# A change to a kernel

A Trainium2 kernel in raw Bass. Each change is traced through the code before it is run; then its result is given, and at the end why.

## The inputs

From the reference program:

~~~python
D_MODEL = 1024
BATCH = 1
SEQ = 2048
DEPTH = 1
CHUNK = 64
Q_BLOCK = 128
MLA_HEADS = 8
QK_NOPE_DIM = 64
QK_ROPE_DIM = 32
V_HEAD_DIM = 64
Q_LORA_RANK = 256
KV_LORA_RANK = 128
ROPE_THETA = 10000.0
ATTN_WIDTH = MLA_HEADS * V_HEAD_DIM
CONV_GROUPS = 8
CONV_DIM = D_MODEL // 2
CONV_WIDTH = 3
MIX_WIDTH = ATTN_WIDTH + CONV_DIM
IN_SIZES = (Q_LORA_RANK, KV_LORA_RANK, QK_ROPE_DIM, CONV_DIM, CONV_DIM, CONV_DIM)
IN_COLS = sum(IN_SIZES)
IN_OFFSETS = tuple(int(v) for v in np.cumsum(IN_SIZES)[:-1])
N_GROUPS = 4
EXPERTS_PER_GROUP = 8
N_EXPERTS = N_GROUPS * EXPERTS_PER_GROUP
TOP_K = 2
D_EXPERT = 256
DISPATCH_BLOCK = 128
N_MOD = 6
RMS_EPS = 1e-6
NEG_INF = -1e30
kernel_name = 'hymba_mla_shortconv_hmoe_adaln_block'
~~~

The reference program's inputs, by name, type and shape:

~~~text
x: float32 [1, 2048, 1024]
c: float32 [1, 1024]
positions: int32 [1, 2048]
w_ada: float32 [1, 1024, 6144]
b_ada: float32 [1, 6144]
norm1_g: float32 [1, 1024]
w_in: float32 [1, 1024, 1952]
q_norm_g: float32 [1, 256]
kv_norm_g: float32 [1, 128]
w_uq: float32 [1, 256, 768]
w_uk: float32 [1, 128, 512]
w_uv: float32 [1, 128, 512]
conv_w: float32 [1, 3, 512]
conv_b: float32 [1, 512]
attn_out_g: float32 [1, 512]
conv_out_g: float32 [1, 512]
w_out: float32 [1, 1024, 1024]
norm2_g: float32 [1, 1024]
w_router_group: float32 [1, 1024, 4]
b_router_group: float32 [1, 4]
w_router_expert: float32 [1, 1024, 32]
b_router_expert: float32 [1, 32]
w_exp_gate: float32 [1, 32, 1024, 256]
w_exp_up: float32 [1, 32, 1024, 256]
w_exp_down: float32 [1, 32, 256, 1024]
final_g: float32 [1024]
~~~

## The kernel

This version passes the check below. Parts that the changes do not touch are left out, as marked.

~~~python
import math
from contextlib import ExitStack
import numpy as np
import concourse.bass as bass
from concourse import mybir
P = 128
F32 = mybir.dt.float32
F32R = mybir.dt.float32r
BF16 = mybir.dt.bfloat16
I32 = mybir.dt.int32
ALU = mybir.AluOpType
ACT = mybir.ActivationFunctionType
# ... lines 13 to 15 left out
S = 2048
NT = S // P
# ... lines 18 to 21 left out
NOPE = 64
ROPE = 32
QKD = NOPE + ROPE
# ... lines 25 to 39 left out
ROUNDS = -(-S // CAP)
# ... lines 41 to 43 left out
SM = 1.0 / math.sqrt(QKD)
C_ID, C_ONE, C_TRI, C_FOLD = 0, 128, 256, 384
# ... lines 46 to 59 left out
def constants():
    c = np.zeros((P, C_ALL), np.float32)
    c[:, C_ID:C_ID + P] = np.eye(P)
# ... lines 63 to 77 left out
    c[:, C_DUMP:C_DUMP + NEXP] = S + np.arange(P)[:, None] + np.arange(NEXP) % 2 * CAP
# ... lines 79 to 83 left out
class Steps:
    def __init__(self, eng, sem):
        self.eng, self.sem, self.count, self.last = eng, sem, {}, None
        self.it, self.per, self.base = None, {}, {}
    def __call__(self, ins, sem=None):
        sem = sem or self.sem
# ... lines 90 to 92 left out
    def wait(self):
        if self.last is not None:
            n = self.count[self.last.name]
            self.eng.wait_ge(self.last, n if self.it is None else self.it * self.per[self.last.name] + n)
    def enter(self, it, per):
        self.it, self.per, self.base, self.last = it, {s.name: n for s, n in per.items()}, dict(self.count), None
    def leave(self, trips):
        self.wait()
# ... lines 101 to 114 left out
SLICES = 4 + 3 * NCH
# ... lines 116 to 131 left out
def project(nc, T, st):
    with ExitStack() as ctx:
        sb = lambda name, shape, dt=F32: ctx.enter_context(nc.sbuf_tensor(name, shape, dt))
        sem = lambda name: st["done_sems"].append(ctx.enter_context(nc.semaphore(name))) or st["done_sems"][-1]
        cst, cols, modc, csil, g1row, g2row, fgrow, cs, qn, kvn, KR, mix_dram, mod_dram = (st[k] for k in (
            "cst", "cols", "modc", "csil", "g1row", "g2row", "fgrow", "cs", "qn", "kvn", "KR", "mix_dram", "mod_dram"))
# ... lines 138 to 155 left out
        posi, turns = KR[:].bitcast(I32), t3
# ... lines 157 to 180 left out
        def slice_made(S):
            return made(S // SLICES, SLICE_USER[S % SLICES])
# ... lines 183 to 190 left out
        def loaded(S):
            return 16 * sum(3 if s % SLICES == KR_SLICE else 1 for s in range(S % 2, S + 1, 2))
        @block.sync
        def _(sp):
# ... lines 195 to 201 left out
            def load_slice(S):
                j, col = S % 2, SLICE_COL[S % SLICES]
                if S >= 2:
                    sp.wait_ge(wlo_done, S - 1)
                if col is not None:
                    sp.dma_start(wraw[:, j], w_in[:, :, col:col + P]).then_inc(ld_w[j], 16)
                else:
                    h = ROPE // 2
                    sp.dma_start(wraw[:, j, :, 0:NOPE + ROPE], w_in[:, :, KR_COL - NOPE:KR_COL + ROPE]).then_inc(ld_w[j], 16)
                    sp.dma_start(wraw[:, j, :, QKD:QKD + h], w_in[:, :, KR_COL + h:KR_COL + ROPE]).then_inc(ld_w[j], 16)
                    sp.dma_start(wraw[:, j, :, QKD + h:P], w_in[:, :, KR_COL:KR_COL + h]).then_inc(ld_w[j], 16)
# ... lines 213 to 232 left out
            sp.dma_start(wuq[:, :, 0:HEADS * QKD], q).then_inc(ld_up, 16)
            sp.dma_start(wuq[:, :, HEADS * QKD:], q[:, :, 0:QKD]).then_inc(ld_up, 16)
            for w, name, more in ((wuk, "w_uk", 1), (wuv, "w_uv", 2)):
                src = T[name].rearrange("l p n -> p (l n)")
                sp.dma_start(w[:, 0:HEADS * NOPE], src).then_inc(ld_up, 16)
                sp.dma_start(w[:, HEADS * NOPE:], src[:, 0:more * NOPE]).then_inc(ld_up, 16)
# ... lines 239 to 272 left out
        def _(pe):
            ones = cst[:, C_ONE:C_ONE + P]
            def turn(n, k):
                if n * KD + k >= 4:
                    pe.wait_ge(hf_done, n * KD + k - 3)
                for q in range(GT):
                    ins = pe.transpose(bank[:, k % 4, q * P:(q + 1) * P], xt[:, q, k * P:(k + 1) * P],
                                       cst[:, C_ID:C_ID + P])
# ... lines 281 to 285 left out
            def product(n, s):
                S = n * SLICES + s
                out = half_of(n, SLICE_USER[s])
                pe.wait_ge(wlo_done, S + 1)
                free_half(n, SLICE_USER[s])
                for k in range(KD):
                    if s == 0:
                        pe.wait_ge(lo_done, n * KD + k + 1)
                    for j, (w, h) in enumerate(((whi, hhi), (whi, hlo), (wlo, hhi))):
                        ins = pe.matmul(out, w[:, S % 3, k], h[:, n % 2, k], start=k == 0 and j == 0,
# ... lines 296 to 309 left out
            pe.transpose(bank[:, 7, 0:R_ALL], prow[0:R_ALL, :], cst[0:R_ALL, C_ID:C_ID + R_ALL]
# ... lines 311 to 334 left out
        def _(ve):
            V = Steps(ve, dve_step)
            def split_slice(S):
                if S < NG * SLICES:
                    ve.wait_ge(whi_done, S + 1)
                    V(ve.tensor_tensor(wlo[:, S % 3], wraw[:, S % 2], whi[:, S % 3].bitcast(F32), ALU.subtract), wlo_done)
            def angles(n):
# ... lines 342 to 344 left out
                V.wait()
                V(ve.tensor_copy(posf, posi[:, at(n)]))
                V.wait()
                V(ve.tensor_scalar(posf, posf, cst[:, C_FREQ:C_FREQ + 1], None, ALU.mult))
                V.wait()
                V(ve.tensor_scalar(turn, posf, 1 / TWO_PI, cst[:, C_TURN:C_TURN + 1], ALU.mult, ALU.add))
                V.wait()
                V(ve.tensor_scalar(turn, turn, ROUND, ROUND, ALU.add, ALU.subtract))
                for part in (PI_1, PI_2, PI_3, PI_4):
                    V.wait()
                    V(ve.scalar_tensor_tensor(posf, turn, -part, posf, ALU.mult, ALU.add))
                V.wait()
                V(ve.tensor_scalar(posf, posf, cst[:, C_PHASE:C_PHASE + 1], PI_IN, ALU.add, ALU.min))
                V.wait()
                V(ve.tensor_scalar(posf, posf, -PI_IN, None, ALU.max), angle_ready)
            def signs(n):
                ve.wait_ge(sines_done, n + 1)
                V(ve.tensor_scalar(cs[:, at(n)], cs[:, at(n)], cst[:, C_SIGN:C_SIGN + 1], None, ALU.mult))
                V.wait()
                V(ve.memset(cs[0:64, at(n)], 1.0))
            def x_means(n):
                if n < NG:
                    ve.wait_ge(x_squared, GT * (n + 1))
                    V.wait()
                    V(ve.tensor_scalar(sr[:], ss[:], 1 / D, EPS, ALU.mult, ALU.add))
                    V.wait()
# ... lines 371 to 376 left out
            def rest(n, k):
                if n < NG:
                    ve.wait_ge(hi_done, n * KD + k + 1)
                    V(ve.tensor_tensor(hlo[:, n % 2, k], hf[:, k % 2], hhi[:, n % 2, k].bitcast(F32), ALU.subtract), lo_done)
            def inverse(n, user, j, width):
                ve.wait_ge(product_done, made(n, user))
                V.wait()
                V(ve.tensor_scalar(rq[:, j], half_of(n, user), 1 / width, EPS, ALU.mult, ALU.add), dve_read)
                V.wait()
                V(ve.reciprocal(rq[:, j], rq[:, j]), inverse_ready)
            def gate_in(n, g):
                ve.wait_ge(product_done, made(n, f"c{g}"))
                ve.wait_ge(*read_by(n, f"u{g}"))
                V.wait()
                V(ve.tensor_copy(z[:, 0:TAPS - 1], halo[:, g]))
                V(ve.tensor_tensor(z[:, TAPS - 1:], half_of(n, f"c{g}"), uc[:], ALU.mult), dve_read)
                V.wait()
# ... lines 394 to 396 left out
                for i in (1, 0):
                    V.wait()
                    V(ve.scalar_tensor_tensor(t3[:], z[:, i:i + 512], tap(i), t3[:], ALU.mult, ALU.add))
            def gate_out(n, g):
# ... lines 401 to 403 left out
                V.wait()
                V(ve.tensor_tensor(conv[:, g % 2], half_of(n, f"b{g}"), t3[:], ALU.mult), conv_done)
            def late_half(h, j):
# ... lines 407 to 410 left out
                for k in range(j * KD // 2, (j + 1) * KD // 2):
                    V.wait()
# ... lines 413 to 421 left out
            for j in range(2):
                a, w = acc[:, j, 0:D], wada[j]
                ve.wait_ge(ld_wada[j], 16)
                V.wait()
                V(ve.tensor_scalar(a, w[:, 0:D], csil[:, 0:1], None, ALU.mult))
                for k in range(1, KD):
                    V.wait()
# ... lines 429 to 433 left out
            V.wait()
            V(ve.tensor_tensor(modc[:, 0:16], bank[:, 6, 0:16], cols[:, 0:16], ALU.add))
            V.wait()
# ... lines 437 to 439 left out
            for k in range(KD):
                rest(0, k)
                if k == 3:
                    split_slice(1)
            for n in range(NG):
                for s in range(SLICES):
# ... lines 446 to 456 left out
                    if s == 3:
# ... lines 458 to 461 left out
                        V.wait()
# ... lines 463 to 473 left out
                    if s == 6:
                        ve.wait_ge(product_done, made(n, "fold"))
                        V(ve.tensor_copy(KR[64:128, at(n)], half_of(n, "fold")[64:128]), dve_read)
# ... lines 477 to 480 left out
                    if 0 <= s - TURN_AFTER - 1 < KD:
                        rest(n + 1, s - TURN_AFTER - 1)
# ... lines 483 to 485 left out
        def _(act):
            A = Steps(act, silu_done)
            def split_slice(S):
                if S < NG * SLICES:
                    act.wait_ge(ld_w[S % 2], loaded(S))
                    if S >= 3:
                        act.wait_ge(product_done, slice_made(S - 3))
                    A(act.activation(whi[:, S % 3], wraw[:, S % 2], ACT.Copy), whi_done)
            def squares(n, tiles):
                if n < NG:
# ... lines 496 to 498 left out
                    for q in tiles:
                        A.wait()
# ... lines 501 to 505 left out
            def copy_in(n, k):
                if n < NG:
# ... lines 508 to 514 left out
                    A.wait()
# ... lines 516 to 525 left out
                A(act.activation(rq[:, j], rq[:, j], ACT.Sqrt), scale_ready)
            def copy_u(n, g):
                act.wait_ge(product_done, made(n, f"u{g}"))
                act.wait_ge(product_done, made(n, "sumq"))
                if n or g:
                    act.wait_ge(*read_by(n if g else n - 1, f"c{g - 1 if g else NCH - 1}"))
                A(act.activation(uc[:], half_of(n, f"u{g}"), ACT.Copy), act_read)
            act.wait_ge(ld_small, 16 * 11)
            A(act.activation(csil[:], ccol, ACT.Silu), silu_done)
            act.wait_ge(cols_turned, 1)
            squares(0, range(GT))
            root_x(0)
            split_slice(0)
            split_slice(1)
            act.wait_ge(mod_ready, 1)
            for k in range(KD):
                copy_in(0, k)
            for n in range(NG):
                for s in range(SLICES):
                    split_slice(n * SLICES + s + 2)
                    if s == 0:
                        evacuate(n, "q0", qn[:, 0, at(n)], 0)
                    if s == 1:
                        squares(n + 1, (0, 1))
                        evacuate(n, "q1", qn[:, 1, at(n)], 1)
                    if s == 2:
                        act.wait_ge(angle_ready, n + 1)
                        A(act.activation(cs[:, at(n)], cs[:, at(n)], ACT.Sin), sines_done)
                        squares(n + 1, (2, 3))
                        evacuate(n, "kv", kvn[:, at(n)], 2)
                    if s == 3:
                        root_x(n + 1)
                    if s in (4, 7, 10, 13):
                        copy_u(n, (s - 4) // 3)
                    if s == 5:
                        root(n, 0)
                    if s == 6:
                        root(n, 1)
                    if 0 <= s - TURN_AFTER - 1 < KD:
                        copy_in(n + 1, s - TURN_AFTER - 1)
GQ = 4
GROUPS = NT // GQ
STEP_OF = [(g, kt) for g in range(GROUPS) for kt in range(GQ * (g + 1))]
STEPS_HEAD = len(STEP_OF)
CHUNK_OF = [(i, n) for i in range(NT) for n in range(i // GQ + 1)]
assert len(CHUNK_OF) == STEPS_HEAD
AHEAD = 20
LEAD = 1
TILE_END = [CHUNK_OF.index((i, i // GQ)) for i in range(NT)]
SPREAD = [TILE_END[GQ * (g + 1) - 1] + 2 - AHEAD for g in range(GROUPS)]
SPREAD_AT = {m % STEPS_HEAD: (g, m < 0) for g, m in enumerate(SPREAD)}
MAXIMA_AHEAD = sum(c < AHEAD for c in TILE_END)
GROUPS_AHEAD = sum(m < 0 for m in SPREAD)
PART_AT = {2 + 3 * c: c for c in range(8)}
KEYS_AFTER, QUERIES_SPLIT_AFTER, QUERIES_REST_AFTER = 1, 2, 3
V_PARTS = NT // 4
V_AT = [(1, STEPS_HEAD - NT + 4 * (v + 1)) if v < V_PARTS - 1 else (0, 1) for v in range(V_PARTS)]
V_EARLY = V_PARTS - 1
V_EARLY_AFTER, V_EARLY_BANK = (1, 2, 5), (0, 1, 4)
DIVIDE_AT = {m: (g, r) for g, steps in ((GROUPS - 1, (6, 7, 8, 10)), (0, (12, 13, 14, 16)),
                                        (1, (18, 19, 20, 22)), (2, (28, 29, 30, 31)))
             for r, m in enumerate(steps)}
def attend(nc, T, st):
    with ExitStack() as ctx:
        sb = lambda name, shape, dt=F32: ctx.enter_context(nc.sbuf_tensor(name, shape, dt))
        sem = lambda name: ctx.enter_context(nc.semaphore(name))
        cst, cols, cs, qn, kvn, KR, mix_dram = (st[k] for k in (
            "cst", "cols", "cs", "qn", "kvn", "KR", "mix_dram"))
        Qhi, Qlo = sb("Qhi", [P, 2, S], F32R), sb("Qlo", [P, 2, S], F32R)
        Khi, Klo = sb("Khi", [P, 2, S], F32R), sb("Klo", [P, 2, S], F32R)
        VV = sb("VV", [P, NT, 4, VD])
        probs = sb("probs", [P, 4 * 512])
        qf, turned_q = sb("qf", [P, 2, 512]), sb("turned_q", [P, 512])
        diag, onesr = sb("diag", [P, 2, 512], F32R), sb("onesr", [P, P], F32R)
        rs, on = sb("rs", [VD, 512]), sb("on", [VD, 2, 512])
        raw = sb("raw", [P, 2, 512])
        wuq, wuk, wuv = (st[k] for k in ("wuq", "wuk", "wuv"))
        wq, wk = sb("wq", [P, 2, KQ, P]), sb("wk", [P, 2, NOPE])
# ... lines 604 to 611 stand in the diff
        khi_done, qf_ready, qhi_done, qlo_done = (sem(n) for n in ("khi_done", "qf_ready", "qhi_done", "qlo_done"))
        plain_done, plain_read, max_ready, diag_ready, spread_done, neg_copied = (sem(n) for n in (
            "plain_done", "plain_read", "max_ready", "diag_ready", "spread_done", "neg_copied"))
        scores_done, out_done, out_free, divided = (sem(n) for n in (
            "scores_done", "out_done", "out_free", "divided"))
        stored = [sem("on_stored0"), sem("on_stored1")]
        dve_step, passed_pool = sem("dve_step2"), st["passed_pool"]
        block = ctx.enter_context(nc.Block())
        def key_cols(i, n):
            return min(512, (i + 1) * P - n * 512)
        def first_tile(g, kt):
            return max(kt - GQ * g, 0)
        def step_of(ap, m):
            if m == STEPS_HEAD - 1:
                return ap[:, 3 * 512:3 * 512 + P]
            return ap[:, m % 3 * 512 + first_tile(*STEP_OF[m]) * P:(m % 3 + 1) * 512]
        def chunk_at(m):
            return (m + AHEAD) % STEPS_HEAD, m + AHEAD >= STEPS_HEAD
        def maxima_before(m):
            return sum(chunk_at(k)[0] in TILE_END for k in range(m))
        @block.sync
        def _(sp):
            for k in range(2):
                sp.dma_start(qf[QKD:QKD + 1 + GQ, k], T["consts"][QKD:QKD + 1 + GQ, C_ROWS + k * 512:C_ROWS + (k + 1) * 512]
                             ).then_inc(ld_rows, 16)
            sp.sem_inc(stored[0], 16)
            sp.sem_inc(out_done, 1)
            sp.sem_inc(divided, 2)
            for s in st["done_sems"]:
                sp.sem_clear(s)
            with sp.Fori(0, HEADS // 2) as hp:
                for b in range(2):
                    for g in range(GROUPS):
                        sp.wait_ge(divided, hp * 2 * GROUPS + (b * GROUPS + g + 4))
                        sp.dma_start(mix_dram[VD * b:VD * (b + 1), bass.ds(hp, 1), g * 512:(g + 1) * 512],
                                     on[:, (g + 1) % 2:(g + 1) % 2 + 1]).then_inc(stored[(g + 1) % 2], 16)
            sp.wait_ge(stored[0], 16 * (HEADS * GROUPS // 2 + 1))
            sp.wait_ge(stored[1], 16 * HEADS * GROUPS // 2)
        @block.tensor
        def _(pe):
            def make(c, b):
                n = c // 2
                if c % 2 == 0:
                    ins = pe.matmul(made[0:NOPE], wk[:, b], kvn[:, n * 512:(n + 1) * 512], start=True, stop=True)
                else:
                    for k in range(KQ):
                        ins = pe.matmul(made, wq[:, b, k], qn[:, k, n * 512:(n + 1) * 512],
                                        start=k == 0, stop=k == KQ - 1)
                ins.then_inc(made_done, 1)
            def make_values(v, pair, out=made):
                for j in range(4):
                    t = v * 4 + j
                    ins = pe.matmul(out[:, j * P:(j + 1) * P], kvn[:, t * P:(t + 1) * P],
                                    wuv[:, bass.ds(pair * 2 * VD, 2 * VD)], start=True, stop=True)
                ins.then_inc(vmade_done, 1)
            def plain_scores(chunk, b, seq):
                i, n = CHUNK_OF[chunk]
                w = key_cols(i, n)
                if not (isinstance(seq, int) and seq < 2):
                    pe.wait_ge(plain_read, seq - 1)
                pe.matmul(plain[:, chunk % 2, 0:w], Qhi[0:QKD, b, i * P:(i + 1) * P],
                          Khi[0:QKD, b, n * 512:n * 512 + w], start=True, stop=True).then_inc(plain_done, 1)
            def spread_maxima(g, head):
                pe.wait_ge(diag_ready, head * NT + GQ * (g + 1))
                if not (isinstance(head, int) and g == 0):
                    pe.wait_ge(neg_copied, head * GROUPS + g)
                pe.matmul(spread, onesr[:], diag[:, g % 2], start=True, stop=True).then_inc(spread_done, 1)
            pe.wait_ge(weights_ready, 1)
            for n in range(4):
                pe.matmul(bank[0:NOPE, n], wk[:, 0], kvn[:, n * 512:(n + 1) * 512], start=True, stop=True
                          ).then_inc(made_done, 1)
            for n in range(4):
                for k in range(KQ):
                    ins = pe.matmul(bank[:, 4 + n], wq[:, 0, k], qn[:, k, n * 512:(n + 1) * 512],
                                    start=k == 0, stop=k == KQ - 1)
                ins.then_inc(made_done, 1)
# ... lines 688 to 699 stand in the diff
                j = first_tile(g, kt)
                out = scores[:, m % 2, j * P:512]
                q = slice(g * 512 + j * P, (g + 1) * 512)
                k = slice(kt * P, (kt + 1) * P)
                if kt == 0:
                    pe.wait_ge(neg_copied, head * GROUPS + (g + 1))
                if not (isinstance(head, int) and m < 2):
# ... lines 707 to 717 stand in the diff
            for m in range(LEAD):
                score(m, 0, 0)
            with pe.Fori(0, HEADS // 2) as hp:
                for b in range(2):
                    head = hp * 2 + b
                    nxt = hp * 2 + (b + 1)
                    def value(m):
                        g, kt = STEP_OF[m]
                        pe.wait_ge(exp_done, hp * 2 * STEPS_HEAD + (b * STEPS_HEAD + m + 1))
                        if kt == 0:
                            pe.wait_ge(out_free, head * GROUPS + g)
                        if b == 0 and m == 0:
                            pe.wait_ge(v_copied, hp * V_PARTS + V_EARLY)
                        if b == 0 and (g, kt) == (GROUPS - 1, 4 * V_EARLY):
                            pe.wait_ge(v_copied, hp * V_PARTS + V_PARTS)
                        j = first_tile(g, kt)
                        out = outp[:, g % 2, j * P:512]
                        last = kt == GQ * (g + 1) - 1
                        ins = pe.matmul(out, VV[:, kt, 2 * b:2 * b + 2].rearrange("p c d -> p (c d)"),
                                        step_of(probs, m), start=kt == 0, stop=last)
                        if last:
                            ins.then_inc(out_done, 1)
                    for m in range(STEPS_HEAD):
                        if m + LEAD < STEPS_HEAD:
                            score(m + LEAD, b, head)
                        else:
                            score(m + LEAD - STEPS_HEAD, 1 - b, nxt)
                        chunk, ahead = chunk_at(m)
                        i, n = CHUNK_OF[chunk]
                        if i % GQ == 0 and n == 0:
                            pe.wait_ge(qlo_done, (nxt if ahead else head) * 4 + (i // GQ + 1))
                        plain_scores(chunk, 1 - b if ahead else b, hp * 2 * STEPS_HEAD + (b * STEPS_HEAD + AHEAD + m))
                        if m in PART_AT:
                            c = PART_AT[m]
                            if c == 0:
# ... lines 753 to 759 stand in the diff
                                    pe.wait_ge(made_dve, nxt * 8)
                            else:
                                pe.wait_ge(made_dve, nxt * 8 + c)
                            make(c, 1 - b)
                        if (b, m) in V_AT:
                            v = V_AT.index((b, m))
                            if v == 0:
                                pe.wait_ge(made_dve, nxt * 8 + 8)
                            else:
                                pe.wait_ge(v_copied, hp * V_PARTS + (v if b == 0 else V_PARTS + v))
                            make_values(v, hp + b)
                        value(m)
                        if m in SPREAD_AT:
                            g, ahead = SPREAD_AT[m]
                            spread_maxima(g, nxt if ahead else head)
        @block.vector
        def _(ve):
            W = Steps(ve, dve_step)
            def weights(b, head):
                h = ROPE // 2
                at = head * QKD
                W(ve.tensor_copy(wq[:, b, :, 0:QKD], wuq[:, :, bass.ds(at, QKD)]))
                W(ve.tensor_copy(wq[:, b, :, QKD:QKD + h], wuq[:, :, bass.ds(at + (NOPE + h), h)]))
                W(ve.tensor_copy(wq[:, b, :, QKD + h:P], wuq[:, :, bass.ds(at + NOPE, h)]))
                W(ve.tensor_copy(wk[:, b], wuk[:, bass.ds(head * NOPE, NOPE)]), weights_ready)
            def part(c, b, head):
                n = c // 2
                at = slice(n * 512, (n + 1) * 512)
                if c % 2 == 0:
                    ve.wait_ge(khi_done, head * 4 + (n + 1))
                    W(ve.tensor_tensor(Klo[0:NOPE, b, at], made[0:NOPE], Khi[0:NOPE, b, at].bitcast(F32),
                                       ALU.subtract), made_dve)
                else:
                    ve.wait_ge(made_done, head * 8 + (c + 1))
                    ve.wait_ge(qlo_done, head * 4 + max(n - 1, 0))
                    W.wait()
                    W(ve.tensor_tensor(qf[0:QKD, n % 2], made[0:QKD], cs[0:QKD, at], ALU.mult))
                    W(ve.tensor_tensor(turned_q[NOPE:QKD], made[QKD:P], cs[QKD:P, at], ALU.mult), made_dve)
                    W.wait()
                    W(ve.tensor_tensor(qf[NOPE:QKD, n % 2], qf[NOPE:QKD, n % 2], turned_q[NOPE:QKD], ALU.add),
                      qf_ready)
            def maximum(chunk, seq):
                i, n = CHUNK_OF[chunk]
                last = chunk == TILE_END[i]
                w = key_cols(i, n)
                ve.wait_ge(plain_done, seq + 1)
                if last:
                    W(ve.memset(plain[0:64, chunk % 2, w - 64:w], -BIG))
                    W.wait()
                W(ve.tensor_reduce(cmax[:, i % 2, n:n + 1], plain[:, chunk % 2, 0:w], AX.X, ALU.max), plain_read)
                if last:
                    W.wait()
                    W(ve.tensor_reduce(nmax[:, i:i + 1], cmax[:, i % 2, 0:n + 1], AX.X, ALU.max, negate=True),
                      max_ready)
            def divide(r, g, head):
                if r == 0:
                    ve.wait_ge(out_free, head * GROUPS + (g + 2))
                    W.wait()
                W(ve.reciprocal(rs[:, r * P:(r + 1) * P], raw[VD:P, g % 2, r * P:(r + 1) * P]))
                if r == 3:
                    p = (g + 1) % 2
# ... lines 821 to 828 stand in the diff
                W(ve.tensor_tensor(Klo[0:NOPE, 0, at], bank[0:NOPE, n], Khi[0:NOPE, 0, at].bitcast(F32),
                                   ALU.subtract), made_dve)
            for n in range(4):
                at = slice(n * 512, (n + 1) * 512)
                ve.wait_ge(made_done, 4 + n + 1)
                ve.wait_ge(qlo_done, max(n - 1, 0))
                W.wait()
                W(ve.tensor_tensor(qf[0:QKD, n % 2], bank[0:QKD, 4 + n], cs[0:QKD, at], ALU.mult))
                W(ve.tensor_tensor(turned_q[NOPE:QKD], bank[QKD:P, 4 + n], cs[QKD:P, at], ALU.mult), made_dve)
# ... lines 838 to 852 stand in the diff
                W.enter(hp, {dve_step: 2 * (3 + 4 + NT + GROUPS * 4), weights_ready: 2, made_dve: 16, qf_ready: 8,
                             plain_read: 2 * STEPS_HEAD, max_ready: 2 * NT, divided: 2 * GROUPS})
                for b in range(2):
                    for m in range(STEPS_HEAD):
                        g, kt = STEP_OF[m]
                        maximum(chunk_at(m)[0], hp * 2 * STEPS_HEAD + (b * STEPS_HEAD + AHEAD + m))
                        if m == 0:
                            W.wait()
                            weights(1 - b, hp * 2 + (b + 1))
                        if PART_AT.get(m - KEYS_AFTER, 1) % 2 == 0:
                            part(PART_AT[m - KEYS_AFTER], 1 - b, hp * 2 + (b + 1))
                        if PART_AT.get(m, 0) % 2:
                            part(PART_AT[m], 1 - b, hp * 2 + (b + 1))
                        if m in DIVIDE_AT:
                            d, r = DIVIDE_AT[m]
                            divide(r, d, hp * 2 + (b - 1 if d == GROUPS - 1 else b))
                    if b == 0:
                        W.wait()
                W.leave(HEADS // 2)
            for r in range(4):
                divide(r, GROUPS - 1, HEADS - 1)
        @block.scalar
        def _(act):
            A = Steps(act, exp_done)
            def part(c, b, head):
                n = c // 2
                at = slice(n * 512, (n + 1) * 512)
                if c % 2 == 0:
                    act.wait_ge(made_done, head * 8 + (c + 1))
                    A(act.activation(Khi[0:NOPE, b, at], made[0:NOPE], ACT.Copy), khi_done)
                else:
                    act.wait_ge(qf_ready, head * 4 + (n + 1))
                    A(act.activation(Qhi[0:QKD, b, at], qf[0:QKD, n % 2], ACT.Copy), qhi_done)
            def copy_values(v, pair, src=made):
                act.wait_ge(vmade_done, pair * V_PARTS + (v + 1))
                A(act.activation(VV[:, v * 4:(v + 1) * 4, 0::2],
                                 src.rearrange("p (t c d) -> p t c d", c=2, d=VD), ACT.Copy), v_copied)
            def copy_maxima(g, b, head):
                act.wait_ge(spread_done, head * GROUPS + (g + 1))
                A(act.activation(Qhi[QKD:QKD + 1, b, g * 512:(g + 1) * 512], spread[QKD:QKD + 1], ACT.Copy),
                  neg_copied)
            def copy_out(g, head):
                act.wait_ge(out_done, head * GROUPS + (g + 2))
                act.wait_ge(divided, head * GROUPS + (g + 2))
                A(act.activation(raw[:, g % 2], outp[:, g % 2], ACT.Copy), out_free)
            below = slice(QKD, QKD + 1 + GQ)
            def rope(b):
                A(act.activation(Khi[NOPE:QKD, b], KR[NOPE:QKD], ACT.Copy), rope_ready)
            def mask_rows(b, g):
                for k, parts in enumerate((Khi, Qhi)):
                    A(act.activation(parts[below, b, g * 512:(g + 1) * 512], qf[below, k], ACT.Copy), rows_act)
            rope(0)
            for n in range(4):
                at = slice(n * 512, (n + 1) * 512)
                act.wait_ge(made_done, n + 1)
                A(act.activation(Khi[0:NOPE, 0, at], bank[0:NOPE, n], ACT.Copy), khi_done)
            act.wait_ge(ld_rows, 32)
            for n in range(4):
                part(2 * n + 1, 0, 0)
                if n < V_EARLY:
                    copy_values(n, 0, bank[:, V_EARLY_BANK[n]])
                mask_rows(0, n)
            rope(1)
            for g in range(GROUPS_AHEAD):
                copy_maxima(g, 0, 0)
            for n in range(4):
                mask_rows(1, n)
            act.wait_ge(out_set, 1)
            with act.Fori(0, HEADS // 2) as hp:
                for b in range(2):
                    for m in range(STEPS_HEAD):
                        g, kt = STEP_OF[m]
                        j = first_tile(g, kt)
                        act.wait_ge(scores_done, hp * 2 * STEPS_HEAD + (b * STEPS_HEAD + m + 1))
                        A(act.activation(step_of(probs, m), scores[:, m % 2, j * P:512], ACT.Exp), exp_done)
                        if kt == 0:
                            copy_out((g - 1) % GROUPS, hp * 2 + (b if g else b - 1))
                        if PART_AT.get(m - KEYS_AFTER, 1) % 2 == 0:
                            part(PART_AT[m - KEYS_AFTER], 1 - b, hp * 2 + (b + 1))
                        if PART_AT.get(m - QUERIES_SPLIT_AFTER, 0) % 2:
                            part(PART_AT[m - QUERIES_SPLIT_AFTER], 1 - b, hp * 2 + (b + 1))
                        if (b, m - 1) in V_AT:
                            copy_values(V_AT.index((b, m - 1)), hp + b)
                        if m - 1 in SPREAD_AT:
                            g, ahead = SPREAD_AT[m - 1]
                            copy_maxima(g, 1 - b if ahead else b, hp * 2 + (b + ahead))
            copy_out(GROUPS - 1, HEADS - 1)
        @block.gpsimd
        def _(po):
            def rest(n, b, head):
                at = slice(n * 512, (n + 1) * 512)
                hold(po, qhi_done, head * 4 + (n + 1), passed_pool)
                po.tensor_tensor(Qlo[0:QKD, b, at], qf[0:QKD, n % 2], Qhi[0:QKD, b, at].bitcast(F32), ALU.subtract
                                 ).then_inc(qlo_done, 1)
            def diagonal(i, head):
# ... lines 948 to 965 stand in the diff
                for b in range(2):
                    for m in range(STEPS_HEAD):
                        chunk, ahead = chunk_at(m)
                        if chunk in TILE_END:
                            diagonal(TILE_END.index(chunk), hp * 2 + (b + ahead))
                        if PART_AT.get(m - QUERIES_REST_AFTER, 0) % 2:
                            rest(PART_AT[m - QUERIES_REST_AFTER] // 2, 1 - b, hp * 2 + (b + 1))
def mix(nc, T, st):
    with ExitStack() as ctx:
        sb = lambda name, shape, dt=F32: ctx.enter_context(nc.sbuf_tensor(name, shape, dt))
        sem = lambda name: ctx.enter_context(nc.semaphore(name))
        cst, cols, modc, g1row, g2row, logits, mix_dram, mod_dram, x2_dram, xs_dram = (st[k] for k in (
            "cst", "cols", "modc", "g1row", "g2row", "logits", "mix_dram", "mod_dram", "x2_dram", "xs_dram"))
        macc = sb("macc_all", [P, LATE_HALVES, 512])
        NR = NGRP + NEXP
        wout = sb("wout", [P, 2 * NCH, D])
        whi, wlo = sb("whi", [P, 2 * NCH, D], F32R), sb("wlo", [P, 2 * NCH, D], F32R)
        mhi, mlo = sb("mhi", [P, 2, 2 * NCH, P], F32R), sb("mlo", [P, 2, 2 * NCH, P], F32R)
        wr, wrs = sb("wr", [P, KD, NR]), sb("wrs", [P, KD, NR])
        shift = sb("shift", [P, KD, P])
        rbias = sb("rbias", [P, NR])
        xin, mixed = sb("xin", [P, 2, D]), sb("mixed", [P, 2, 2 * NCH, P])
        sq, sqs = sb("sq", [P, 2 * NCH, P]), sb("sqs", [P, 2, P])
        junk = sb("junk", [P, D])
        x2, xs, xT = sb("x2", [P, 2, D]), sb("xs", [P, 2, D]), sb("xT", [P, 2, KD, P])
        mstat, xstat = sb("mstat", [P, 2, 2, 2]), sb("xstat", [P, 2, 3])
        bank = ctx.enter_context(nc.psum_tensor("mbank", [P, 8, 512], F32))
        sums, logit_bank, turn = bank[:, 0, 0:2], bank[:, 1, 0:NR], bank[:, 2:4]
        product = [bank[:, 4:6], bank[:, 6:8]]
        ld_wout, ld_r, ld_macc = [sem("ld_wout0"), sem("ld_wout1")], sem("ld_r"), [sem(f"ld_macc{n}") for n in range(3)]
        mod_summed, mod_read = sem("mod_summed"), sem("mod_read")
        ld_xin, ld_mixed = [sem("ld_xin0"), sem("ld_xin1")], [sem("ld_mixed0"), sem("ld_mixed1")]
        st_x2, st_xs = [sem("st_x20"), sem("st_x21")], [sem("st_xs0"), sem("st_xs1")]
        folded, whi_ready, wlo_even, wlo_odd = (
            sem(n) for n in ("folded", "whi_ready", "wlo_even", "wlo_odd"))
        shift_ready, rbias_done = sem("shift_ready"), sem("rbias_done")
        m_squared, m_reduced, m_summed, m_mean, m_inverse, m_scale = (sem(n) for n in (
            "m_squared", "m_reduced", "m_summed", "m_mean", "m_inverse", "m_scale"))
        mhi_ready, mlo_ready = sem("mhi_ready"), sem("mlo_ready")
        attn_done, conv_done, attn_added, x2_ready, x2_squared, x2_scale, xs_ready = (sem(n) for n in (
            "attn_done", "conv_done", "attn_added", "x2_ready", "x2_squared", "x2_scale", "xs_ready"))
        x2_step = sem("x2_step")
        x_turned, x_copied, routed, logit_ready = (sem(n) for n in ("x_turned", "x_copied", "routed", "logit_ready"))
        passed, passed_pool = st["passed"], st["passed_pool"]
        block = ctx.enter_context(nc.Block())
        x_rows = T["x"].rearrange("b s d -> (b s) d")
        def tiles(eng, step):
            step(0, 0)
            step(1, 1)
            with eng.Fori(0, (NT - 4) // 2) as i:
                for b in range(2):
                    step(i * 2 + (2 + b), b)
            step(NT - 2, 0)
            step(NT - 1, 1)
        def uses(t, b):
            return t // 2 * 16 if isinstance(t, int) else (t - b) * 8
        @block.sync
        def _(sp):
            for n, part in enumerate((slice(0, 2), slice(2, 6), slice(6, 8))):
                sp.dma_start(macc[:, part], mod_dram[:, part]).then_inc(ld_macc[n], 16)
            def load_mixers(t, b):
                sp.dma_start(mixed[:, b], mix_dram[:, :, bass.ds(t * P, P)]).then_inc(ld_mixed[b], 16)
            def load_x(t, b):
                sp.dma_start(xin[:, b], x_rows[bass.ds(t * P, P), :]).then_inc(ld_xin[b], 16)
            def store(t, b):
                sp.wait_ge(x2_ready, t + 1)
                sp.dma_start(x2_dram[bass.ds(t * P, P), :], x2[:, b]).then_inc(st_x2[b], 16)
                sp.wait_ge(xs_ready, t + 1)
                sp.dma_start(xs_dram[bass.ds(t * P, P), :], xs[:, b]).then_inc(st_xs[b], 16)
            load_mixers(0, 0)
            w_out = T["w_out"].rearrange("l (k p) n -> p (l k) n", p=P)
            for h in range(2):
                sp.dma_start(wout[:, h * NCH:(h + 1) * NCH], w_out[:, h * NCH:(h + 1) * NCH]).then_inc(ld_wout[h], 16)
            load_mixers(1, 1)
            load_x(0, 0)
            load_x(1, 1)
            with sp.Fori(0, (NT - 2) // 2) as i:
# ... lines 1043 to 1055 left out
        def _(pe):
            ident = cst[:, C_ID:C_ID + P]
            def part(h, b, done):
                for k in range(h * NCH, (h + 1) * NCH):
                    for j, (m, w) in enumerate(((mhi, whi), (mlo, whi), (mhi, wlo))):
# ... lines 1061 to 1127 left out
        def _(ve):
# ... lines 1129 to 1193 left out
            for k in range(2 * NCH + 1):
# ... lines 1195 to 1199 left out
                if k % 2:
                    ve.wait_ge(whi_ready, k)
                    ve.tensor_tensor(wlo[:, k - 1], wout[:, k - 1], whi[:, k - 1].bitcast(F32), ALU.subtract
# ... lines 1203 to 1247 left out
        def _(po):
            def step(t, b):
                hold(po, mhi_ready, t + 1, passed_pool)
                po.tensor_tensor(mlo[:, b], mixed[:, b], mhi[:, b].bitcast(F32), ALU.subtract
                                 ).then_inc(mlo_ready, 1)
            step(0, 0)
            for k in range(1, 2 * NCH, 2):
                po.wait_ge(whi_ready, k + 1)
                po.tensor_tensor(wlo[:, k], wout[:, k], whi[:, k].bitcast(F32), ALU.subtract).then_inc(wlo_odd, 1)
# ... lines 1257 to 1260 left out
def route(nc, T, st):
    with ExitStack() as ctx:
        sb = lambda name, shape, dt=F32: ctx.enter_context(nc.sbuf_tensor(name, shape, dt))
        sem = lambda name: ctx.enter_context(nc.semaphore(name))
        cst, logits, gates, rank, marks, rounds = (st[k] for k in (
            "cst", "logits", "gates", "rank", "marks", "rounds"))
# ... lines 1267 to 1281 left out
        def across(ap, n, k):
            return ap.to_broadcast([P, n, k])
        def repeat(ap, n):
            return ap.unsqueeze(1).to_broadcast([P, n, ap.shape[-1]])
        @block.vector
        def _(ve):
            V = Steps(ve, dve_step)
            def do(ins, sem=None):
                V(ins, sem)
                V.wait()
# ... lines 1292 to 1296 left out
            do(ve.tensor_tensor(g1[:], G, across(top, NT, NGRP), ALU.subtract), less_best)
# ... lines 1298 to 1302 left out
            do(ve.tensor_scalar(gpen[:], gone[:], BIG, BIG, ALU.mult, ALU.subtract))
# ... lines 1304 to 1307 left out
            on_experts = lambda ap: ap.unsqueeze(3).to_broadcast([P, NT, NGRP, EPG])
# ... lines 1309 to 1322 left out
            do(ve.tensor_tensor(dexp[:], best[:, 1], best[:, 0], ALU.subtract), pair_less)
# ... lines 1324 to 1328 left out
            for k in range(2):
                do(ve.tensor_tensor(marks[:, :, k, 0:NEXP], pick[:, :, k],
                                    cst[:, C_SLOT:C_SLOT + NT].unsqueeze(2).to_broadcast([P, NT, NEXP]), ALU.mult))
                do(ve.tensor_scalar(marks[:, :, k, 2 * NEXP:3 * NEXP], pick[:, :, k], float(1 + k), None, ALU.mult))
                do(ve.tensor_scalar(marks[:, :, k, NEXP:2 * NEXP], pick[:, :, k], cst[:, C_PART:C_PART + 1], None, ALU.mult))
            for i, left in enumerate((gates, gleft[:, 0], gleft[:, 1])):
                do(ve.tensor_copy(gpart[:, i], left if i else gates[:]))
                if i < 2:
                    do(ve.tensor_tensor(gleft[:, i], left if i else gates[:], gpart[:, i], ALU.subtract))
# ... lines 1338 to 1365 left out
def experts(nc, T, st):
    with ExitStack() as ctx:
        sb = lambda name, shape, dt=F32: ctx.enter_context(nc.sbuf_tensor(name, shape, dt))
        sem = lambda name: ctx.enter_context(nc.semaphore(name))
        cst, modc, rank, marks, rounds, xs_dram, x2_dram, g2row = (st[k] for k in (
            "cst", "modc", "rank", "marks", "rounds", "xs_dram", "x2_dram", "g2row"))
# ... lines 1372 to 1471 left out
        def _(pe):
            n_rounds = load_rounds(pe)
            ident = cst[:, C_ID:C_ID + P]
# ... lines 1475 to 1505 left out
            def down(out, b, lo, hi, done):
                for f in range(KF):
                    for j, (a, w) in enumerate(((ahi, dhi), (alo, dhi), (ahi, dlo))):
# ... lines 1509 to 1550 left out
        def _(ve):
# ... lines 1552 to 1565 left out
            def split_down(q, b, r):
                ve.wait_ge(dhi_ready, r * NEXP + q * 2 + (b + 1))
                ve.tensor_tensor(dlo[:, b], wd[:, b], dhi[:, b].bitcast(F32), ALU.subtract).then_inc(dlo_ready, 1)
            def middle(q, b, r):
# ... lines 1570 to 1579 left out
                ve.tensor_tensor(alo[:, b], aT[:], ahi[:, b].bitcast(F32), ALU.subtract).then_inc(mlp_step, 1)
# ... lines 1581 to 1599 left out
            with ve.Fori(0, n_rounds) as r:
                ve.wait_ge(table_summed, r * 3)
                ve.wait_ge(dve_step, r * TABLE_STEPS)
                ve.tensor_tensor(inslot[:], cst[:, C_SLOT:C_SLOT + CAP].unsqueeze(1).to_broadcast([P, NT * 2, CAP]),
                                 rank[:].unsqueeze(2).to_broadcast([P, NT * 2, CAP]), ALU.is_equal
# ... lines 1605 to 1611 left out
                for j, (tab, psum, dump, row, dest, gate) in enumerate((
# ... lines 1613 to 1708 left out
        sem = lambda name: ctx.enter_context(nc.semaphore(name))
# ... lines 1710 to 1760 left out
def program(nc, T, out):
    with ExitStack() as whole:
# ... lines 1763 to 1766 left out
        st = {"done_sems": [], "cst": keep("cst", [P, C_SMALL]), "cols": keep("cols", [P, 96]), "modc": keep("modcol", [P, 32]),
              "csil": keep("csil", [P, KD]),
              "mod_dram": scratch("mod_dram", [P, LATE_HALVES, 512]), "g1row": keep("g1row", [P, D]), "g2row": keep("g2row", [P, D]), "fgrow": keep("fgrow", [P, D]),
              "mix_dram": scratch("mix_dram", [P, 2 * NCH, S]), "x2_dram": scratch("x2_dram", [S + 2 * CAP, D]),
              "xs_dram": scratch("xs_dram", [S, D])}
        st["passed"], st["passed_pool"] = (whole.enter_context(nc.semaphore(n)) for n in ("passed", "passed_pool"))
        with ExitStack() as mixers:
            left = tensor(mixers)
            st["cs"] = left("cs", [P, S])
            st["wuq"] = left("wuq", [P, KQ, (HEADS + 1) * QKD])
            st["wuk"], st["wuv"] = left("wuk", [P, (HEADS + 1) * NOPE]), left("wuv", [P, (HEADS + 2) * VD])
            st["qn"], st["kvn"], st["KR"] = left("qn", [P, KQ, S]), left("kvn", [P, S]), left("KR", [P, S])
# ... lines 1779 to 1790 left out
def kernel(**inputs):
# ... lines 1792 to 1798 left out
    out = nc.dram_tensor("out", [1, S, D], F32, kind="ExternalOutput").ap()
# ... lines 1800 to 1802 left out
~~~

## The check

Each version is built for the chip and then run in the instruction-level simulator with its race detector on. The run must end, and the outputs must be finite and agree with the reference within bounds. A version can fail by a data race, a semaphore race, a deadlock, NaN or inf, wrong values, a read of memory that it has not written, or a refusal by the build. The simulator fills memory that was never written with NaN and refuses most reads of bytes that still belong to an earlier tile. The race detector takes semaphore waits and drains, with what follows from them, as order. Queue order serves between TensorE's matmuls and transposes, except in the row-tile case below; on another engine it does not order a compute instruction's write after an earlier compute instruction's read, whatever the distance. It also counts as data races, when nothing orders them, two engines on one PSUM bank and 32-partition quadrant, reads included; two matmuls from different row tiles of one tiling mode into one bank and quadrant; and two Pool instructions in which different Q7 cores both read or both write the same 16 partitions, the cores being counted from each operand's start partition. A wait on an engine's compute instruction covers its earlier compute instructions. Most reads of SBUF or PSUM bytes last written under another tensor's name are refused, padding included.

## Change 1, to the kernel above

~~~diff
--- before.py
+++ after.py
@@ -604,8 +604,7 @@
         cmax, nmax = sb("cmax", [P, 2, 4]), sb("nmax", [P, NT])
         bank = ctx.enter_context(nc.psum_tensor("tbank", [P, 8, 512], F32))
         scores, plain, outp, made, spread = bank[:, 0:2], bank[:, 2:4], bank[:, 4:6], bank[:, 6], bank[:, 7]
-        rope_ready, rows_act, rows_pool, rope_rest, filled = (sem(n) for n in (
-            "rope_ready", "rows_act", "rows_pool", "rope_rest", "filled"))
+        rope_ready, rows_act, rope_rest, filled = (sem(n) for n in ("rope_ready", "rows_act", "rope_rest", "filled"))
         weights_ready, made_done, vmade_done, made_dve, v_copied = (sem(n) for n in (
             "weights_ready", "made_done", "vmade_done", "made_dve", "v_copied"))
         ld_rows, exp_done, out_set = sem("ld_rows"), sem("exp_done"), sem("out_set")
@@ -688,12 +687,15 @@
             for v in range(V_EARLY):
                 pe.wait_ge(made_dve, V_EARLY_AFTER[v])
                 make_values(v, 0, bank[:, V_EARLY_BANK[v]])
-            pe.wait_ge(made_dve, 8)
-            pe.wait_ge(qlo_done, 4)
+            pe.wait_ge(made_dve, 6)
             pe.wait_ge(rope_ready, 1)
             for chunk in range(AHEAD):
+                i, n = CHUNK_OF[chunk]
+                if i % GQ == 0 and n == 0:
+                    pe.wait_ge(qlo_done, i // GQ + 1)
                 plain_scores(chunk, 0, chunk)
                 if chunk - AHEAD in SPREAD:
+                    pe.wait_ge(made_dve, 8)
                     spread_maxima(SPREAD.index(chunk - AHEAD), 0)
             def score(m, b, head):
                 g, kt = STEP_OF[m]
@@ -707,11 +709,12 @@
                     pe.wait_ge(exp_done, head * STEPS_HEAD + (m - 1))
                 every = QKD + 1 + (GQ if kt >= GQ * g else 0)
                 pe.matmul(out, Khi[0:every, b, k], Qhi[0:every, b, q], start=True, stop=False)
-                pe.matmul(out, Klo[0:QKD + 1, b, k], Qhi[0:QKD + 1, b, q], start=False, stop=False)
-                pe.matmul(out, Khi[0:QKD + 1, b, k], Qlo[0:QKD + 1, b, q], start=False, stop=True
+                pe.matmul(out, Klo[0:QKD, b, k], Qhi[0:QKD, b, q], start=False, stop=False)
+                pe.matmul(out, Khi[0:QKD, b, k], Qlo[0:QKD, b, q], start=False, stop=True
                           ).then_inc(scores_done, 1)
             pe.wait_ge(rows_act, 8)
-            pe.wait_ge(rows_pool, 2)
+            pe.wait_ge(made_dve, 8)
+            pe.wait_ge(qlo_done, 4)
             pe.wait_ge(rope_rest, 1)
             pe.wait_ge(filled, 2)
             pe.wait_ge(v_copied, V_EARLY)
@@ -753,7 +756,6 @@
                                 pe.wait_ge(weights_ready, nxt + 1)
                                 if b == 0:
                                     pe.wait_ge(rows_act, 16)
-                                    pe.wait_ge(rows_pool, 4)
                                     pe.wait_ge(rope_rest, 2)
                                     pe.wait_ge(v_copied, hp * V_PARTS + V_PARTS)
                                 else:
@@ -821,8 +823,12 @@
                     ve.wait_ge(stored[p], (head * 2 + (g + 1) // 2) * 16)
                     W.wait()
                     W(ve.tensor_tensor(on[:, p], raw[0:VD, g % 2], rs[:], ALU.mult), divided)
+            def rope_low(b):
+                ve.wait_ge(rope_ready, b + 1)
+                W(ve.tensor_tensor(Klo[NOPE:QKD, b], KR[NOPE:QKD], Khi[NOPE:QKD, b].bitcast(F32), ALU.subtract), rope_rest)
             weights(0, 0)
             W(ve.tensor_copy(onesr[:], cst[:, C_ONE:C_ONE + P]))
+            rope_low(0)
             for n in range(4):
                 at = slice(n * 512, (n + 1) * 512)
                 ve.wait_ge(khi_done, n + 1)
@@ -838,15 +844,11 @@
                 W.wait()
                 W(ve.tensor_tensor(qf[NOPE:QKD, n % 2], qf[NOPE:QKD, n % 2], turned_q[NOPE:QKD], ALU.add),
                   qf_ready)
-            W.wait()
+                for chunk in range(AHEAD):
+                    if n == min(CHUNK_OF[chunk][0] // GQ + 1, 3):
+                        W.wait()
+                        maximum(chunk, chunk)
             W(ve.memset(outp[:, 1], 1.0), out_set)
-            def rope_low(b):
-                ve.wait_ge(rope_ready, b + 1)
-                W(ve.tensor_tensor(Klo[NOPE:QKD, b], KR[NOPE:QKD], Khi[NOPE:QKD, b].bitcast(F32), ALU.subtract), rope_rest)
-            rope_low(0)
-            W.wait()
-            for chunk in range(AHEAD):
-                maximum(chunk, chunk)
             rope_low(1)
             W.wait()
             with ve.Fori(0, HEADS // 2) as hp:
@@ -948,18 +950,13 @@
                 hold(po, max_ready, head * NT + (i + 1), passed_pool)
                 po.tensor_scalar(diag[:, i // GQ % 2, i % GQ * P:(i % GQ + 1) * P], cst[:, C_ID:C_ID + P],
                                  nmax[:, i:i + 1], None, ALU.mult).then_inc(diag_ready, 1)
-            zero = cst[QKD:QKD + 1, C_ID:C_ID + 1].to_broadcast([1, S])
-            for b in range(2):
-                for k, lows in enumerate((Klo, Qlo)):
-                    po.tensor_scalar(lows[QKD:QKD + 1, b], zero, 0.0, None, ALU.mult).then_inc(rows_pool, 1)
-                    po.wait_ge(rows_pool, 2 * b + k + 1)
-                if b == 0:
+            for n in range(4):
+                rest(n, 0, 0)
+                if n == 0:
                     for k in (1, 3):
                         po.memset(VV[:, :, k], 1.0).then_inc(filled, 1)
                         po.wait_ge(filled, k // 2 + 1)
-                    for n in range(4):
-                        rest(n, 0, 0)
-                    po.wait_ge(qlo_done, 4)
+            po.wait_ge(qlo_done, 4)
             for i in range(MAXIMA_AHEAD):
                 diagonal(i, 0)
             with po.Fori(0, HEADS // 2) as hp:
~~~

### Trace

1. The hunks in order.
- Semaphore list: `rows_pool` is dropped.
- PE preamble: the wait `made_dve, 8` becomes `made_dve, 6`. The wait `qlo_done, 4` is split into `i // GQ + 1` per query block. `made_dve, 8` is placed inside the `if chunk - AHEAD in SPREAD` branch.
- `score`: the Klo and Qlo products shrink from 97 to 96 rows. Waits `made_dve, 8` and `qlo_done, 4` come after the preamble, and the `rows_pool` wait goes.
- PE loop: `rows_pool, 4` goes.
- DVE helper: `rope_low` is defined earlier, and `rope_low(0)` is issued before the Klo loop.
- DVE preamble: `maximum(chunk, chunk)` moves inside the `for n in range(4)` query loop (banks 2 and 3, `cmax`, `nmax`).
- Pool: the zero rows of Klo and Qlo are removed, `rest(0)` comes before the `VV` memsets, and the other `rest` calls follow.

2. Removed rows: does any read of row 96 of `Klo` or `Qlo` remain? `score` now reads `Klo[0:QKD]` and `Qlo[0:QKD]`, which are rows 0 to 95. `Klo` 0:64 comes from the Klo loop, 64:96 from `rope_low`, and `Qlo[0:QKD]` from `rest`. Row 96 of both held zeros, so the sum is unchanged. `Khi[QKD]` times `Qhi[QKD]` is still in the first product. All three products start at partition 0 and cover the same output columns, with `start=True` only on the first. Nothing reads an unwritten row.

3. `rows_pool`: the increments and the waits at 2 and 4 disappear together, as does the name. No printed user remains.

4. `rope_low(0)` moved up: it waits for `rope_ready` 1, given by `rope(0)`, the first ACT instruction, which waits for nothing in this block. It writes `Klo[64:96, 0]`, disjoint from the following 0:64 writes. It closes.

5. PE wait `made_dve, 6`: is `plain` (banks 2 and 3) free? Those banks held the key products for n = 2, 3. ACT copies them out with `khi_done`, and DVE reads them after `khi_done, n + 1` and then raises `made_dve` to 4. A value of 6 covers both readers, because the DVE waited for ACT. Banks 2 and 3 are free.

6. Which instructions raise `made_dve` in the preamble? The four Klo subtractions give 1 to 4. The `turned_q` multiplies of n = 0, 1, 2, 3 give 5, 6, 7, 8. Those in `part` belong to the hardware loop, after the preamble. So 8 exists only once the DVE has issued the n = 3 `turned_q` multiply.

7. Tables. `CHUNK_OF` has one chunk per tile for i = 0..3 (chunks 0 to 3), two for i = 4..7 (chunks 4 to 11), and three for i = 8..11 (chunks 12 to 23). `TILE_END[3]` = 3, `TILE_END[7]` = 11, `TILE_END[11]` = 23. With `AHEAD` = 20, `SPREAD` = 3 + 2 - 20 = -15, 11 + 2 - 20 = -7, then 5 and 21. In the preamble `chunk - AHEAD in SPREAD` is true at chunk 5 (g = 0) and at chunk 13 (g = 1).

8. DVE order under `n == min(CHUNK_OF[chunk][0] // GQ + 1, 3)`. At n = 0 there is no chunk. At n = 1 there are chunks 0 to 3, at n = 2 chunks 4 to 11, and at n = 3 chunks 12 to 19. The inner loop sits in the body of `for n in range(4)`, after that n's `qf_ready`.

9. First trips. n = 0 gives `made_dve` 5 and `qf_ready` 1; n = 1 gives 6 and 2. PE has issued the early values after 1, 2 and 5, and passes `made_dve, 6` and `rope_ready, 1`. ACT `part(1, 0, 0)` raises `qhi_done` to 1, Pool `rest(0)` raises `qlo_done` to 1, and PE passes its wait at chunk 0. `maximum` 0 to 3 drain, with PE held by `plain_read, seq - 1` at most two ahead. The VV memsets on Pool need nothing from the PE. This part runs.

10. Middle trip. At n = 2 the DVE waits for `qlo_done` 1, raises `made_dve` to 7 and `qf_ready` to 3, then starts `maximum(4)` through `maximum(11)`. PE waits for `qlo_done` 2 at chunk 4, which `rest(1)` gives. It issues chunk 4, and chunk 5 once `plain_read` is 4. `plain_done` reaches 6.

11. After chunk 5, is the spread branch satisfiable? PE runs `pe.wait_ge(made_dve, 8)` with the value at 7. The DVE finishes `maximum(4)` and `maximum(5)`, then `maximum(6)` does `ve.wait_ge(plain_done, seq + 1)`, that is 7. Chunk 6 is issued by PE only after the spread branch of chunk 5. The n = 3 `turned_q` multiply, which alone gives 8, follows `maximum(11)` on the DVE. PE waits for DVE, DVE waits for PE, and no other engine raises either semaphore.

12. Does another wait form the same ring? `spread_maxima(0, 0)` also waits for `diag_ready` 4. Pool issues `diagonal` only after all four `rest` calls and `po.wait_ge(qlo_done, 4)`. `rest(3)` needs `qhi_done` 4, which needs `qf_ready` 4, again DVE's n = 3. So a second cycle stands through Pool, independent of the `made_dve` wait.

13. Could a race come earlier? Until chunk 5, the accesses touched are banks 2 and 3 (step 5), `qf` slots guarded by `qlo_done, max(n - 1, 0)`, and `cmax` guarded by `W.wait()`. `mask_rows` writes partitions 96 to 100 of Khi and Qhi, while `plain_scores` reads 0 to 95. `spread` in bank 7 is never reached. No unordered pair appears.

14. Forecast: the cycle of step 11 depends on fixed counts and holds on every schedule, before the head loop begins. The other changes close. The run should stall with PE at `made_dve` 8 (value 7) and DVE at `plain_done` 7 (value 6).

Verdict before the run: it deadlocks (chance of passing: 2 in 100).

### Result

The version deadlocked.

~~~text
DeadlockException: Deadlock detected!
simulate(): machine quiescent with 18 timeline(s) still parked — deadlock:
  core 0 I-10404: parked on SemWait { wait: SyncWait { sync_type: semaphore, id: 167, ant_name: Some("divided"), wait_mode: sem_ge_reg, wait_value: None, wait_reg: Some("SP_tmp_4262") }, receive_overhead_ns: 0 }
  core 0 I-4375: parked on SemWait { wait: SyncWait { sync_type: semaphore, id: 149, ant_name: Some("made_dve"), wait_mode: sem_ge_imm, wait_value: Some(8), wait_reg: None }, receive_overhead_ns: 12 }
  core 0 I-5659: parked on SemWait { wait: SyncWait { sync_type: semaphore, id: 158, ant_name: Some("plain_done"), wait_mode: sem_ge_imm, wait_value: Some(7), wait_reg: None }, receive_overhead_ns: 7 }
  core 0 I-6726: parked on SemWait { wait: SyncWait { sync_type: semaphore, id: 155, ant_name: Some("qf_ready"), wait_mode: sem_ge_imm, wait_value: Some(4), wait_reg: None }, receive_overhead_ns: 8 }
[cut]
~~~

## Trying a fix

Steps 11 and 12: PE parks at `made_dve` 8, DVE at `plain_done` 7, and `part` at `qf_ready` 4. The cut message hides the rest. Both spreads must follow chunk 11, freeing bank 7's reader, yet precede chunk 14, whose maximum lets `diagonal(8)` overwrite diag slot 0.

~~~diff
--- before.py
+++ after.py
@@ -695,7 +695,8 @@
                     pe.wait_ge(qlo_done, i // GQ + 1)
                 plain_scores(chunk, 0, chunk)
-                if chunk - AHEAD in SPREAD:
+                if chunk - AHEAD == SPREAD[GROUPS_AHEAD - 1]:
                     pe.wait_ge(made_dve, 8)
-                    spread_maxima(SPREAD.index(chunk - AHEAD), 0)
+                    for g in range(GROUPS_AHEAD):
+                        spread_maxima(g, 0)
             def score(m, b, head):
                 g, kt = STEP_OF[m]
~~~

Both spreads now follow chunk 13. By then `maximum(11)` can finish, so the DVE reaches n = 3, and `rest(3)` and diagonals 0 to 7 follow. ACT copies group 0 before spread 1 needs `neg_copied` 1. Tile 8 still rewrites diag slot 0 only after `plain_done` 15, which covers spread 0. The remaining risk is a fault in the head loop that the stall hid; the printed waits there appear sufficient. Chance of passing: 90 in 100.

The patched version passed the check.

The pass confirms that the cycle is gone. The patch cures it and keeps the early maxima, giving up spread 0's earlier place after chunk 5. "Both spreads must follow chunk 11 [...] yet precede chunk 14" is too strong: only spread 0 has that upper limit, since slot 1 is rewritten from tile 12. Spread 0 could also stand right after chunk 11. No hunk was tested alone, and the patched version was not run on a chip.

## Why change 1 failed

The rule, that a wait needs an increment not itself behind that wait, follows from the code. Before the change the DVE ran all the early maxima after the query loop, so no multiply of that loop stood behind a plain score. A chip would hang too (not run): the Trainium skill's page on debugging hangs names an unsatisfiable set of semaphore waits as a cause.

The trace in hindsight. The forecast was right. Step 11 decided it, with the counts of steps 6 to 10. Step 12's second cycle is also real in the code, but the PE stopped before reaching its `diag_ready` wait, so of its waits the printed message shows only ACT's at `qf_ready` 4 and the DVE's at `plain_done` 7, the second of which belongs to both cycles. The patched version lacks this cycle too, because spread 0 now follows chunk 11, after which the DVE can reach n = 3. It keeps the shortened products, the dropped zero rows and the early `rope_low(0)`, so the simulator raised nothing against steps 2 to 4.

To carry over. When work on one engine is interleaved into a producer loop, list for each consumer wait on the other engine the loop trip that supplies it, and check that nothing the producer runs before that increment, in an earlier trip or in the same one, waits for what lies behind that wait. Include chains through a third engine, such as `diag_ready` through Pool here.
